# A change to a kernel

A Trainium2 kernel in raw Bass. Each change is traced through the code before it is run; then its result is given, and at the end why.

## The inputs

From the reference program:

~~~python
D_MODEL = 1024
BATCH = 1
SEQ = 256
DEPTH = 2
CHUNK = 64
Q_BLOCK = 128
LN_EPS = 1e-5
DEEPNORM_ALPHA = (2 * DEPTH) ** 0.25
DEEPNORM_BETA = (8 * DEPTH) ** -0.25
D_FF = 2816
FFN_RES = 0.5
H_A = 8
HD_A = 64
ROT_A = HD_A // 4
ROPE_THETA = 500000.0
A_W = H_A * 2 * HD_A
H_B = 16
P_B = 64
D_INNER = H_B * P_B
G_B = 2
N_B = 128
CONV_B = 4
CONV_DIM = D_INNER + 2 * G_B * N_B
H_C = 16
HD_C = 64
C_W = H_C * HD_C
N_BRANCH = 3
BR_W = 1024
_SEGMENTS = (A_W, A_W, A_W, D_INNER, CONV_DIM, H_B, C_W, C_W, C_W, N_BRANCH * D_MODEL)
SPLIT_POINTS = tuple(int(v) for v in np.cumsum(_SEGMENTS)[:-1])
N_IN = int(sum(_SEGMENTS))
DEPTH_2 = 1
D_MIX = D_MODEL
HEAD_DIM = 64
GDN_HEADS = (D_MIX // 2) // HEAD_DIM
GDN_WIDTH = GDN_HEADS * HEAD_DIM
CONV_K = 4
SWA_Q_HEADS = (D_MIX // 2) // HEAD_DIM
SWA_KV_HEADS = 2
SWA_GROUP = SWA_Q_HEADS // SWA_KV_HEADS
SWA_Q_WIDTH = SWA_Q_HEADS * HEAD_DIM
SWA_KV_WIDTH = SWA_KV_HEADS * HEAD_DIM
WINDOW = 128
BLOCK = 128
N_GROUPS = 4
def setup_inputs(seed=0):
    out = dict(first_inputs(seed))
    for name, value in second_inputs(seed + 1).items():
        if name != "x":
            out[name + "_2"] = value
    return out
def setup_inputs(seed=0):
    import zlib
    import numpy as np
    out = dict(_drawn_inputs(seed))
    spreads = {}
    factors = {'gate_bias': 8.0,
     'diff_lambda': 3.077,
     'diff_subln_g': 8.0,
     'ssm_conv_b': 7.289,
     'ssm_D': 8.0,
     'ssm_norm_g': 8.0,
     'b_ada_2': 4.749,
     'gdn_out_norm_2': 3.968,
     'q_norm_2': 8.0,
     'k_norm_2': 8.0,
     'sinks_2': 64.0,
     'b_group_2': 24.557,
     'b_router_2': 27.769}
    for name, (base, spread) in spreads.items():
        noise = np.random.default_rng([zlib.crc32(name.encode()), seed]).standard_normal(out[name].shape)
        drawn = base * np.exp(spread * noise) if base else spread * noise
        out[name] = jnp.asarray(drawn.astype(out[name].dtype))
    for name, factor in factors.items():
        out[name] = (out[name] * factor).astype(out[name].dtype)
    return out
~~~

## The kernel

This version passes the check below. Parts that the changes do not touch are left out, as marked.

~~~python
from contextlib import ExitStack
import numpy as np
import concourse.bass as bass
from concourse import mybir
F32 = mybir.dt.float32
F32R = mybir.dt.float32r
I32 = mybir.dt.int32
ACT = mybir.ActivationFunctionType
ALU = mybir.AluOpType
AX = mybir.AxisListType
P = 128
TT = 2
TOK = P * TT
D = 1024
# ... lines 15 to 21 left out
LN_EPS = 1e-5
RMS_EPS = 1e-6
NEG = -1e30
HA, HDA, ROT_A = 8, 64, 16
HB, PB, GB, NB, CONV = 16, 64, 2, 128, 4
# ... lines 27 to 33 left out
H2, HD2, KV2 = 8, 64, 2
# ... lines 35 to 44 left out
ADA_C, ADA_B = 8, 4
# ... lines 46 to 57 left out
ADA_LAYER = ADA_C + ADA_B
ADA_COLS = 6 * D // (LAYERS * ADA_LAYER)
CONSTS = {}
def shape_constants():
# ... lines 62 to 95 left out
SHAPE_CONSTANTS = shape_constants()
def build(nc, A, out, stop=99):
# ... lines 98 to 104 left out
    def sem(name):
        return ctx.enter_context(nc.semaphore(name))
    consts = sb("consts", [P, SHAPE_CONSTANTS.shape[1]])
# ... lines 108 to 115 left out
    small = sb("small", [P, 256])
    zrow = sb("zrow", [1, 512])
    merged = sb("merged", [P, TT, D])
    m1 = sb("m1", [P, 6144])
    work = sb("work", [P, 16384])
    vecs = sb("vecs", [P, 1536])
    ps = ctx.enter_context(nc.psum_tensor("ps", [P, 8, 512], F32))
    def const(name, rows=P):
        at, n = CONSTS[name]
        return consts[0:rows, at:at + n]
    ident = const("ident")
    def view(t, at, *dims):
        n = int(np.prod(dims))
        names = " ".join(f"d{i}" for i in range(len(dims)))
        return t[:, at:at + n].rearrange(f"p ({names}) -> p {names}", **{f"d{i}": d for i, d in enumerate(dims)})
    m2, m3, m4 = work[:, 0:6144], work[:, 6144:8192], work[:, 8192:11264]
    br = view(work, 11264, TT, D)
# ... lines 133 to 138 left out
    def bc(ap, shape):
        return ap.to_broadcast(shape) if not isinstance(shape, int) else ap.to_broadcast([shape])
# ... lines 141 to 150 left out
    pow_asked, pow_done = sem("pow_asked"), sem("pow_done")
# ... lines 152 to 159 left out
    class Block:
# ... lines 161 to 169 left out
        def split(self, q):
# ... lines 171 to 209 left out
    def load_columns(sp, b, w, col, n=512):
# ... lines 211 to 243 left out
        def pe(self, pe, l):
            for kp in range(4):
                for kk in range(2):
                    for t in range(TT):
                        k = 2 * kp + kk
                        at = kk * TOK + t * P
                        ins = pe.transpose(ps[:, kp, at:at + P], self.src[:, t, k * P:(k + 1) * P], ident)
                ins.then_inc(feat_turned, 1)
# ... lines 252 to 255 left out
        def dve(self, dve, l):
            for kp in range(4):
                dve.wait_ge(feat_rounded, turn(l, self.nth, kp))
                k = slice(2 * kp, 2 * kp + 2)
                nc.vector.tensor_tensor(self.dst[1][:, k, :], view_bank(kp, 2, TOK), self.dst[0][:, k, :], ALU.subtract)
    def view_bank(b, *dims):
        names = " ".join(f"d{i}" for i in range(len(dims)))
        n = int(np.prod(dims))
        return ps[:, b, 0:n].rearrange(f"p ({names}) -> p {names}", **{f"d{i}": d for i, d in enumerate(dims)})
# ... lines 265 to 270 left out
    class Gated:
# ... lines 272 to 274 left out
        def sp(self, sp, l):
            def unit(i, c):
# ... lines 277 to 284 left out
        def pe(self, pe, l):
# ... lines 286 to 315 left out
            def unit(i, c):
# ... lines 317 to 320 left out
        def act(self, act, l):
            def split(i, c):
# ... lines 323 to 335 left out
            def unit(i, c):
# ... lines 337 to 339 left out
        def dve(self, dve, l):
            def split(i, c):
# ... lines 342 to 359 left out
            def unit(i, c):
# ... lines 361 to 365 left out
    class Norm:
# ... lines 367 to 373 left out
        def dve(self, dve, l):
            st, mv = view(small, 0, TT, 2, 6), view(small, 24, TT, 2)
# ... lines 376 to 401 left out
        def pe(self, pe, l):
            pe.wait_ge(normed, l * 3 + (self.nth + 1))
            self.toT.pe(pe, l)
# ... lines 405 to 408 left out
    class Project:
        def __init__(self, q, before, blocks):
            self.q, self.before, self.blocks = q, before, blocks
        def sp(self, sp, l):
            for c, (kind, w, col, n, dst) in enumerate(self.blocks):
                load_columns(sp, Block(l, 0, self.q + c), w(l), col, n)
        def pe(self, pe, l):
            for c, (kind, w, col, n, dst) in enumerate(self.blocks):
                b = Block(l, 0, self.q + c)
                for part in range(2):
                    pe.wait_ge(copied[part], l * COPIED_LAYER + (self.before + c + 1))
                    bank = ps[:, 2 * (c % 2) + part, :]
                    if kind == "tok":
                        last = products(pe, bank, xT, part, b, n)
                    else:
                        for f in range(2):
                            at = (2 * part + f) * P
                            for k in range(KT):
                                if part == 0 and f == 0:
                                    await_parts(pe, b, k)
                                last = three(pe, bank[:, f * TOK:(f + 1) * TOK], [h[:, k, at:at + P] for h in (b.hi, b.lo)],
                                             [s[:, k, :] for s in xT], k == 0, k == KT - 1)
                    last.then_inc(blk, 1)
        def copy(self, eng, op, l, part, c):
            kind, w, col, n, dst = self.blocks[c]
            eng.wait_ge(blk, Block(l, 0, self.q + c).done(part))
            bank = 2 * (c % 2) + part
            src = ps[:, bank:bank + 1, 0:n] if kind == "tok" else view_bank(bank, 2, TOK)
# ... lines 437 to 443 left out
        def dve(self, dve, l):
            for c, (kind, w, col, n, dst) in enumerate(self.blocks):
                rest_of_block(dve, Block(l, 0, self.q + c), n)
                if c:
                    self.copy(dve, nc.vector.tensor_copy, l, 1, c - 1)
            self.copy(dve, nc.vector.tensor_copy, l, 1, len(self.blocks) - 1)
# ... lines 450 to 454 left out
    class ModulationPieces:
        rows_par, turned, cols_done = sem("ada_rows"), sem("ada_turned"), sem("ada_cols")
        used = sem("ada_used")
# ... lines 458 to 473 left out
        def sp(self, sp, l, which):
# ... lines 475 to 477 left out
        def pe(self, pe, l, i, c, bank):
            b = self.block(l, i, c)
            pe.wait_ge(wide_full[b.slot], b.landed)
            pe.wait_ge(self.used, l * ADA_LAYER + i * 2 + (c + 1))
            for k in range(KT):
                ins = pe.matmul(ps[:, bank, 0:ADA_COLS], cols2[:, k:k + 1].to_broadcast([P, P]), b.tile[:, k, 0:ADA_COLS], start=(k == 0), stop=(k == KT - 1))
            ins.then_inc(blk, 2)
        def act(self, act, n):
            act.sem_inc(wide_rounded, NR * n)
        def dve(self, dve, l, i, c, bank, diag):
            tiles = ADA_COLS // P
            dve.wait_ge(blk, self.block(l, i, c).done(1))
            nc.vector.tensor_tensor(diag, view_bank(bank, tiles, P), bc(ident.unsqueeze(1), [P, tiles, P]), ALU.mult).then_inc(self.used, 1)
            dve.drain()
            at = l * (ADA_LAYER * tiles) + i * (2 * tiles) + c * tiles
            nc.vector.tensor_reduce(mod_flat[:, bass.ds(at, tiles)], diag, AX.X, ALU.add).then_inc(wide_split, NR)
    pieces = ModulationPieces()
# ... lines 495 to 497 left out
    class DiffAttention:
        par = sem("a_par")
        lam_sum, lam_exp = sem("a_lam_sum"), sem("a_lam_exp")
# ... lines 501 to 505 left out
        out_done, out_copied = sem("a_out"), sem("a_out_copied")
        ready = sem("a_ready")
        qk = [view(m4, 768 * e, 2, TT, P) for e in range(2)]
        v = [view(m4, 768 * e + 512, TT, P) for e in range(2)]
        qT, kT = ([view(scratch, 1024 * e + 512 * j, 2, TOK)[0:HDA] for e in range(2)] for j in range(2))
        sm = [m2[:, 768 * e:768 * e + 768] for e in range(2)]
# ... lines 512 to 517 stand in the diff
        toT = ToFeatures(br, brT, 1)
        def load(self, pool, l):
            pool.dma_start(self.subln, A["diff_subln_g"][bass.ds(l, 1), :].partition_broadcast(P)).then_inc(self.par, 16)
            pool.dma_start(vecs[:, 128:384], A["diff_lambda"].rearrange("l a d -> l (a d)")[bass.ds(l, 1), :].partition_broadcast(P)).then_inc(self.par, 16)
        def pool(self, pool, l):
            pool.wait_ge(self.roped, l + 1)
            carry(pool)
            with pool.Fori(0, HA // 2) as i:
# ... lines 526 to 531 left out
                for e in range(2):
                    pool.wait_ge(self.out_done, n + (e + 1))
                    nc.gpsimd.tensor_copy(self.v[e], qkv_a[:, 2, :, bass.ds(i * (2 * P) + e * P, P)]).then_inc(self.v_staged, 1)
            pool.wait_ge(pow_asked, power(l, 1))
            nc.gpsimd.tensor_tensor(self.st[:, 32:48], self.st[:, 16:32], const("minus_half")[:, 0:16], ALU.pow).then_inc(pow_done, 1)
        def pe(self, pe, l):
            with pe.Fori(0, HA // 2) as i:
                n = l * HA + i * 2
                for e in range(2):
                    pe.wait_ge(self.qk_staged, n + (e + 1))
                    pe.wait_ge(self.out_copied, n + (e + 1))
# ... lines 543 to 571 left out
            pe.wait_ge(self.ready, l + 1)
            self.toT.pe(pe, l)
        def act(self, act, l):
            act.wait_ge(self.lam_sum, l + 1)
            nc.scalar.activation(self.st[:, 52:54], self.st[:, 50:52], ACT.Exp).then_inc(self.lam_exp, 1)
            with act.Fori(0, HA // 2) as i:
                n = l * HA + i * 2
                for e in range(2):
                    act.wait_ge(self.turned, n * 2 + (2 * e + 4))
                    nc.scalar.mul(self.qT[e], view_bank(2 * e, 2, TOK)[0:HDA], HDA ** -0.5).then_inc(self.qT_done, 1)
                for e in range(2):
                    act.wait_ge(self.masked, n + (e + 1))
                    at = 0
                    for t in range(TT):
                        keys = (t + 1) * P
                        for m in range(2):
                            c = 2 * t + m
                            ins = nc.scalar.activation(self.sm[e][:, at:at + keys], self.sm[e][:, at:at + keys], ACT.Exp,
                                                       bias=self.hs[e][:, c:c + 1], accum_out=self.hs[e][:, 4 + c:5 + c])
                            at += keys
                    ins.then_inc(self.exped, 1)
                for e in range(2):
                    act.wait_ge(self.w_turned, n + (e + 1))
                    nc.scalar.copy(self.wT[e], view_bank(2 * e, 3, P)).then_inc(self.wT_done, 1)
# ... lines 596 to 614 stand in the diff
                a, b = maps[:, :, :, 0:half], maps[:, :, :, half:ROT_A]
                cos, sin = (bc(const(c)[:, t * half:(t + 1) * half].unsqueeze(1).unsqueeze(1), [P, 2, 16, half]) for c in ("cos_a", "sin_a"))
                ac, bs, bcs, as_ = (view(m3, 256 + 256 * (4 * t + i), 2, 16, half) if 4 * t + i < 7 else view(m2, 4096, 2, 16, half) for i in range(4))
# ... lines 618 to 621 left out
                dve.drain()
                V.tensor_tensor(a, ac, bs, ALU.subtract)
# ... lines 624 to 629 stand in the diff
                n = l * HA + i * 2
                for e in range(2):
                    dve.wait_ge(self.turned, n * 2 + (2 * e + 5))
                    V.tensor_copy(self.kT[e], view_bank(2 * e + 1, 2, TOK)[0:HDA]).then_inc(self.kT_done, 1)
                for e in range(2):
# ... lines 635 to 641 left out
                    V.tensor_reduce(self.hs[e][:, 2:4], s1[e], AX.X, ALU.max, negate=True).then_inc(self.masked, 1)
                for e in range(2):
# ... lines 644 to 651 left out
                    V.scalar_tensor_tensor(out=w[:, 0:P], in0=s0[e][:, 1, :], scalar=hs[:, 13:14], in1=w[:, 0:P], op0=ALU.mult, op1=ALU.add)
                    V.scalar_tensor_tensor(out=w[:, P:3 * P], in0=s1[e][:, 1, :], scalar=hs[:, 15:16], in1=w[:, P:3 * P],
# ... lines 654 to 672 stand in the diff
    gate_row = m1[0:1, 1024:2048]
    class Merge:
# ... lines 675 to 679 left out
        def sp(self, sp, l):
# ... lines 681 to 689 left out
        def pe(self, pe, l):
            for j, b in enumerate(self.blocks(l)):
                for t in range(TT):
                    bank = ps[:, 2 * j + t, :]
                    if j % 2 == 0:
                        products(pe, bank, brT, t, b).then_inc(blk, 1)
                    else:
                        if j == 1 and t == 0:
                            pe.wait_ge(gate_par, l * 48 + (self.nth + 1) * 16)
                            carry(pe)
                        pe.matmul(bank, const("ones", 1), gate_row[:, (j // 2) * 512:(j // 2 + 1) * 512], start=True, stop=False)
                        products(pe, bank, xT, t, b, start=False).then_inc(blk, 1)
# ... lines 702 to 711 left out
        def dve(self, dve, l):
            blocks = self.blocks(l)
            for b in blocks:
                rest_of_block(dve, b)
            for c in range(2):
                cols = slice(c * 512, (c + 1) * 512)
                for t in range(TT):
                    dve.wait_ge(blk, blocks[2 * c].done(t))
                    dve.wait_ge(gate_done, l * 12 + (self.nth * 4 + 2 * c + t + 1))
                    dst = merged[:, t, cols] if self.nth == 0 else self.gates[:, t, :]
                    ins = nc.vector.tensor_tensor(dst, self.gates[:, t, :], ps[:, 4 * c + t, :], ALU.mult)
                if self.nth:
                    dve.drain()
                    ins = nc.vector.tensor_tensor(merged[:, :, cols], merged[:, :, cols], self.gates, ALU.add)
                ins.then_inc(half_added, 1)
# ... lines 727 to 731 left out
    class StickBreaking:
# ... lines 733 to 735 left out
        out_done, ready = sem("c_out"), sem("c_ready")
        qk = [view(m4, 768 * g, 2, TOK) for g in range(2)]
        v = [view(m4, 768 * g + 512, TT, P) for g in range(2)]
        diag = view(work, 9728, 2, ADA_COLS // P, P)
# ... lines 740 to 803 left out
        def dve(self, dve, l):
            V = nc.vector
            with dve.Fori(0, HC // 4) as i:
                n = l * (HC // 2) + i * 2
                for g in range(2):
                    z = self.z[g]
                    dve.wait_ge(self.scored, n + (g + 3))
                    V.scalar_tensor_tensor(out=z, in0=ps[:, 4 * g:4 * g + 2, 0:384], scalar=HDC ** -0.5,
                                           in1=bc(const("stick_add").unsqueeze(1), [P, 2, 384]), op0=ALU.mult, op1=ALU.add)
                    dve.drain()
                    V.scalar_tensor_tensor(out=self.ab[g], in0=z, scalar=-1.0, in1=z, op0=ALU.mult, op1=ALU.max).then_inc(self.absed, 1)
                for g in range(2):
                    dve.wait_ge(self.logged, n + (g + 1))
                    V.scalar_tensor_tensor(out=self.sp_[g], in0=self.z[g], scalar=0.0, in1=self.lg[g], op0=ALU.max, op1=ALU.add).then_inc(self.stay, 1)
                pieces.dve(dve, l, i, 0, 3, self.diag[:, 0])
                for g in range(2):
                    dve.wait_ge(self.summed, n + (g + 1))
                    V.tensor_tensor(self.a[g], self.z[g], ps[:, 4 * g:4 * g + 2, 0:384], ALU.subtract).then_inc(self.shifted, 1)
                pieces.dve(dve, l, i, 1, 7, self.diag[:, 1])
            self.toT.dve(dve, l)
# ... lines 824 to 830 left out
    class Convolve:
        first, added, done = sem("conv_first"), sem("conv_added"), sem("conv_done")
# ... lines 833 to 844 left out
        def dve(self, dve, l):
            for g in range(CONV_GROUPS):
                dve.wait_ge(self.first, l * CONV_GROUPS + (g + 1))
                for j in range(1, CONV):
                    for c in self.group(g):
                        nc.vector.scalar_tensor_tensor(out=self.dst[:, c, :], in0=self.src[:, c, j:j + TOK], scalar=self.tap(j, c),
                                                       in1=self.dst[:, c, :], op0=ALU.mult, op1=ALU.add)
                    dve.drain()
                dve.sem_inc(self.added, 1)
# ... lines 854 to 858 left out
    class Scan:
        par, pad, cw_turned, cw_done = sem("b_par"), sem("b_pad"), sem("b_cw_turned"), sem("b_cw")
# ... lines 861 to 864 left out
        ready = sem("b_ready")
# ... lines 866 to 876 left out
        tab = view(small, 64, 5, HB)
        st = small[:, 144:208]
        sums = view(small, 208, TT, GB, 2)
        sq = view(m1, 2048, TT, 256)
        diag = view(m1, 5200, 2, ADA_COLS // P, P)
        e, w = ([view(at[0], at[1] + 1536 * n, 3, 4, P) for at in ((m4, 0), (work, 0))] for n in range(2))
        toT = ToFeatures(br, brT, 3)
        def load(self, pool, l):
            pool.dma_start(self.norm_g, A["ssm_norm_g"][bass.ds(l, 1), :].partition_broadcast(P)).then_inc(self.par, 16)
            for dst, name in ((self.dt_bias, "ssm_dt_bias"), (self.a_log, "ssm_A_log"), (self.d_skip, "ssm_D")):
                pool.dma_start(dst, A[name][bass.ds(l, 1), :].partition_broadcast(P)).then_inc(self.par, 16)
            taps = CT * CONV
            pool.dma_start(self.raw[0:taps], layer_of(A["ssm_conv_w"], l).rearrange("j (c p) -> (j c) p", p=P)).then_inc(self.par, 16)
            pool.dma_start(self.raw[taps:taps + CT], A["ssm_conv_b"][bass.ds(l, 1), :].rearrange("z (c p) -> (z c) p", p=P)).then_inc(self.par, 16)
            nc.gpsimd.memset(xbc[:, :, 0:CONV - 1], 0.0)
        def pool(self, pool, l):
            pool.wait_ge(pow_asked, power(l, 2))
            nc.gpsimd.tensor_tensor(self.st[:, 8:12], self.st[:, 4:8], const("minus_half")[:, 0:4], ALU.pow).then_inc(pow_done, 1)
        def pe(self, pe, l):
            n_par = CT * (CONV + 1)
# ... lines 897 to 902 stand in the diff
            pe.matmul(ps[:, 6, 2 * HB:3 * HB], const("ones"), self.tab[:, 0, :], start=True, stop=True).then_inc(self.cum, 1)
            for t in range(TT):
                for c in range(8):
                    if t == 0 and c % 4 == 0:
                        pe.wait_ge(self.convolve.done, l * CONV_GROUPS + (c // 4 + 1))
# ... lines 908 to 913 stand in the diff
                ins = pe.matmul(ps[:, 4 + g, TOK:384], b_[:, P:TOK], c_[:, P:TOK], start=True, stop=True)
            ins.then_inc(self.cb, 1)
# ... lines 916 to 934 left out
            spread(1)
            for q in range(self.QUADS):
# ... lines 937 to 943 stand in the diff
        def act(self, act, l):
# ... lines 945 to 952 left out
            nc.scalar.activation(self.st[:, 0:32], self.st[:, 0:32], ACT.Ln, bias=1.0).then_inc(self.dt_log, 1)
# ... lines 954 to 964 left out
        def dve(self, dve, l):
            V = nc.vector
            dve.wait_ge(self.par, l * 96 + 96)
# ... lines 968 to 977 left out
            V.scalar_tensor_tensor(out=self.tab[:, 0:2, :], in0=self.dtv, scalar=-1.0, in1=bc(self.a_log.unsqueeze(1), [P, TT, HB]),
                                   op0=ALU.mult, op1=ALU.mult).then_inc(self.decay_done, 1)
            dve.wait_ge(self.cum, l + 1)
# ... lines 981 to 986 stand in the diff
                                bc(self.dtv[:, t, :].unsqueeze(2), [P, HB, PB]), ALU.mult)
            dve.wait_ge(self.cb, l + 1)
            for g in range(GB):
                c3 = view_bank(4 + g, 3, P)
# ... lines 991 to 994 left out
            dve.sem_inc(self.table_done, 1)
# ... lines 996 to 1002 left out
            def weights(q):
                dve.wait_ge(self.exped, l * self.QUADS + (q + 1))
                c_b = self.cbm[:, q // 2, :].rearrange("p (b n) -> p b n", b=3)
                V.tensor_tensor(self.w[q % 2], self.e[q % 2], bc(c_b.unsqueeze(2), [P, 3, 4, P]), ALU.mult).then_inc(self.weighed, 1)
# ... lines 1007 to 1018 left out
            for t in range(TT):
                heads = self.xs[:, t, :].rearrange("p (h d) -> p h d", d=PB)
                V.tensor_tensor(heads, heads, bc(self.d_skip.unsqueeze(2), [P, HB, PB]), ALU.mult)
            for q in range(self.QUADS):
                weights(q)
# ... lines 1024 to 1030 stand in the diff
            dve.drain()
            V.tensor_reduce(self.st[:, 0:4], self.sums.rearrange("p t g k -> p (t g) k"), AX.X, ALU.add)
            dve.drain()
            V.tensor_scalar(self.st[:, 4:8], self.st[:, 0:4], float(GB) / D, LN_EPS, ALU.mult, ALU.add).then_inc(pow_asked, 1)
# ... lines 1035 to 1040 left out
            ins.then_inc(self.ready, 1)
            self.toT.dve(dve, l)
    class OutProduct:
        def __init__(self, q, w):
            self.q, self.w = q, w
        def sp(self, sp, l):
            for c in range(2):
                load_columns(sp, Block(l, 0, self.q + c), self.w(l), c * 512)
        def pe(self, pe, l):
            for c in range(2):
                for t in range(TT):
                    products(pe, ps[:, 2 * t + c, :], brT, t, Block(l, 0, self.q + c)).then_inc(blk, 1)
# ... lines 1053 to 1055 left out
        def dve(self, dve, l):
            for c in range(2):
                rest_of_block(dve, Block(l, 0, self.q + c))
    class TurnMerged:
        toT = ToFeatures(merged, brT, 4)
        def pe(self, pe, l):
            self.toT.pe(pe, l)
        def act(self, act, l):
            self.toT.act(act, l)
        def dve(self, dve, l):
            self.toT.dve(dve, l)
# ... lines 1067 to 1098 left out
    def load_second(pool):
        for dst, name in ((a_log2, "a_log_2"), (dt_bias2, "dt_bias_2"), (out_norm2, "gdn_out_norm_2"), (q_norm2, "q_norm_2"),
                          (k_norm2, "k_norm_2"), (sinks2, "sinks_2"), (router_b[:, 0:GROUPS], "b_group_2"), (router_b[:, GROUPS:], "b_router_2")):
            pool.dma_start(dst, A[name].partition_broadcast(P)).then_inc(cols_par, 16)
        for dst, name in ((router_w[:, :, 0:GROUPS], "w_group_2"), (router_w[:, :, GROUPS:], "w_router_2")):
            pool.dma_start(dst, A[name].rearrange("z (k p) n -> p (z k) n", p=P)).then_inc(cols_par, 16)
        for t in range(TT):
            pool.dma_start(pos_i[:, t:t + 1], A["positions_2"][:, t * P:(t + 1) * P].rearrange("b p -> p b")).then_inc(cols_par, 16)
    COLS_PAR = 16 * 12
    class Modulation:
        done, spread = sem("mod_done"), sem("mod_spread")
        def pe(self, pe, l):
            pe.wait_ge(self.done, 1)
            for g in range(2):
                for k in range(KT):
                    ins = pe.matmul(ps[:, 2 * g + k // 4, (k % 4) * P:(k % 4 + 1) * P], mod[:, 2 + 3 * g, k:k + 1].to_broadcast([P, P]), ident,
                                    start=True, stop=True)
            ins.then_inc(self.spread, 1)
# ... lines 1117 to 1120 left out
        def dve(self, dve, l):
            V = nc.vector
            V.tensor_tensor(mod_flat, mod_flat, cols2[:, KT:7 * KT], ALU.add)
            dve.drain()
            dve.sem_inc(self.done, 1)
            for g in range(2):
# ... lines 1127 to 1132 stand in the diff
        def add_gated(self, dve, gate):
            for t in range(TT):
                acc = ps[:, 2 * t:2 * t + 2, :].rearrange("p a b -> p (a b)")
                nc.vector.tensor_tensor(merged[:, t, :], gates2[:, gate, :], acc, ALU.mult)
            dve.drain()
            nc.vector.tensor_tensor(x[:], x[:], merged[:], ALU.add)
            dve.drain()
        def dve(self, dve, l):
# ... lines 1141 to 1150 stand in the diff
                ins = V.tensor_scalar(merged[:, t, :], x[:, t, :], small[:, 4 + t:5 + t], None, ALU.mult)
            ins.then_inc(normed, 1)
            for kp in range(4):
                k = slice(2 * kp, 2 * kp + 2)
                dve.wait_ge(feat_rounded, turn(L2, self.turn, kp))
                V.tensor_copy(xT[0][:, k, :], self.h[:, k, :])
                dve.drain()
                V.tensor_tensor(xT[1][:, k, :], self.h[:, k, :], xT[0][:, k, :], ALU.subtract)
        def pool(self, pool, l):
            pool.wait_ge(pow_asked, power(L2, self.power))
            nc.gpsimd.tensor_tensor(small[:, 4:6], small[:, 2:4], const("minus_half")[:, 0:2], ALU.pow).then_inc(pow_done, 1)
        def pe(self, pe, l):
            pe.wait_ge(normed, L2 * 3 + self.g + 1)
            for kp in range(4):
                for kk in range(2):
                    for t in range(TT):
                        k, at = 2 * kp + kk, kk * TOK + t * P
# ... lines 1168 to 1173 stand in the diff
                                           bias=mod[:, 3 * self.g, k:k + 1], scale=scales[:, self.g, k:k + 1])
                if k % 2:
# ... lines 1176 to 1181 left out
    proj_2 = Project(Q_P2, 0, [("feat", w_2, W2["qkv"] + c * 512, 512, lambda part, c=c: xbc[:, c * 4 + part * 2:c * 4 + part * 2 + 2, CONV - 1:])
                               for c in range(3)]
                     + [("tok", w_2, W2["z"], 512, lambda part: z_2[:, part:part + 1, :]),
                        ("tok", w_2, W2["ab"], 2 * H2, lambda part: ab_2[:, part:part + 1, :]),
                        ("tok", w_2, W2["sq"], 512, lambda part: q_s[:, part:part + 1, :]),
                        ("tok", w_2, W2["skv"], 256, lambda part: kv_s[:, part:part + 1, :])])
    class DeltaRule:
# ... lines 1189 to 1195 stand in the diff
        u0, u0_done, wT_done, state, state_done = (sem(f"g_{n}") for n in ("u0", "u0_done", "wT_done", "state", "state_done"))
        vnew, vnew_done, out_done = sem("g_vnew"), sem("g_vnew_done"), sem("g_out")
# ... lines 1198 to 1202 left out
        q_, k_, v_ = tok[:, :, 0:G2W], tok[:, :, G2W:2 * G2W], tok[:, :, 2 * G2W:]
        vb, kd, kg = (view(m1, 2048 + 1024 * n, TT, G2W) for n in range(3))
        kb, qg = (view(work, 1024 * n, TT, G2W) for n in range(2))
# ... lines 1206 to 1211 left out
        st, stn = ([view(work, 8192 + 512 * e + 256 * n, 4, HD2)[0:HD2] for e in range(2)] for n in range(2))
# ... lines 1213 to 1215 left out
        tab = view(small, 0, 6, TT, H2)
        sp_ = view(small, 96, TT, H2)
# ... lines 1218 to 1229 stand in the diff
            n_par = CT * CONV
            pe.wait_ge(self.par, 16)
            pe.transpose(ps[:, 7, 0:n_par], self.raw, ident[0:n_par, 0:n_par]).then_inc(self.cw_turned, 1)
            pe.wait_ge(self.decay, 1)
            g2 = self.tab[:, 0].rearrange("p t h -> p (t h)")
            pe.matmul(ps[:, 6, 0:16], const("upto"), g2, start=True, stop=True)
            pe.matmul(ps[:, 6, 16:32], const("ones"), g2, start=True, stop=True).then_inc(self.cum, 1)
# ... lines 1237 to 1242 left out
            head = lambda ap, t, e, h: ap[:, t, (4 * e + h) * HD2:(4 * e + h + 1) * HD2]
            heads = [(t, h) for t in range(TT) for h in range(4)]
            for e in range(2):
                pe.wait_ge(self.scaled, 1)
                if e:
                    pe.wait_ge(self.splitT, 2)
# ... lines 1249 to 1253 left out
                ins.then_inc(self.split, 1)
            for e in range(2):
                pe.wait_ge(self.splitT, 4)
# ... lines 1257 to 1294 left out
                pe.wait_ge(self.lt1_done, LEVELS * 2 + e - 3)
                update(e, False)
# ... lines 1297 to 1302 stand in the diff
                ins.then_inc(self.u0, 1)
            for e in range(2):
                pe.wait_ge(self.u0_done, e + 1)
                for h in range(4):
                    ins = pe.matmul(ps[0:HD2, 4 * e + 2, cols(h)], head(self.kd, 0, e, h), self.vn[e][:, h, :], start=True, stop=True)
# ... lines 1308 to 1324 left out
        def act(self, act, l):
# ... lines 1326 to 1363 left out
            act.sem_inc(self.copied, 1)
        def dve(self, dve, l):
# ... lines 1366 to 1377 left out
            V.scalar_tensor_tensor(out=self.tab[:, 0], in0=a, scalar=-1.0, in1=bc(self.anu.unsqueeze(1), [P, TT, H2]), op0=ALU.mult, op1=ALU.mult).then_inc(self.decay, 1)
# ... lines 1379 to 1384 left out
            dve.sem_inc(self.cums, 1)
            dve.wait_ge(self.tok_done, 1)
            sq = view(m3, 0, TT, 16, HD2)
# ... lines 1388 to 1393 left out
            V.tensor_scalar(self.ss, self.ss, RMS_EPS, None, ALU.add).then_inc(pow_asked, 1)
# ... lines 1395 to 1398 left out
            V.tensor_scalar(r2[:, :, 0:H2], r2[:, :, 0:H2], HD2 ** -0.5, None, ALU.mult)
            dve.drain()
            for t in range(TT):
# ... lines 1402 to 1411 stand in the diff
            for e in range(2):
                dve.wait_ge(self.split, e + 1)
# ... lines 1414 to 1419 stand in the diff
                    t, h = divmod(s, 4)
                    ins = V.tensor_scalar(self.e[e][:, s, :], ps[:, t, h * P:(h + 1) * P], self.tab[:, 1, t, 4 * e + h:4 * e + h + 1], 0.0, ALU.subtract, ALU.min)
                ins.then_inc(self.seg, 1)
                dve.wait_ge(self.dec, e + 1)
                V.tensor_tensor(self.e[e], self.e[e], bc(const("upto").unsqueeze(1), [P, 8, P]), ALU.mult)
# ... lines 1425 to 1431 left out
            def copy_lt(e):
                V.tensor_copy(self.LT[e][:, 4:8, :], view_bank(4 * e + 1, 4, P)).then_inc(self.lt1_done, 1)
            def next_level(e, mask):
                V.tensor_tensor(self.LmT[e], self.mT[e], bc(mask, [P, 8, P]), ALU.mult)
                dve.drain()
                dve.sem_inc(self.level, 1)
# ... lines 1438 to 1473 left out
            sq = view(m3, 0, TT, G2W)
# ... lines 1475 to 1489 left out
    class WindowAttention:
        roped, angles_done, trig_done = sem("s_roped"), sem("s_angles"), sem("s_trig")
        turned, qT_done, kT_done, scored, masked, exped = (sem(f"s_{n}") for n in ("turned", "qT", "kT", "scored", "masked", "exped"))
        weighed, w_turned, wT_done, out_done, ready = (sem(f"s_{n}") for n in ("weighed", "w_turned", "wT", "out", "ready"))
        HEADS = H2 + KV2
        qk = view(m2, 0, TT, HEADS, HD2)
        sq = view(m3, 0, TT, HEADS, HD2)
# ... lines 1497 to 1599 left out
        def dve(self, dve, l):
            V = nc.vector
            heads = lambda ap: ap.rearrange("p t (h d) -> p t h d", d=HD2)
# ... lines 1603 to 1676 left out
        def pe(self, pe, l):
            for t in range(TT):
                for k in range(KT):
                    for j in range(2):
                        stat = xT[j][:, k, t * P:(t + 1) * P].bitcast(F32)
                        ins = pe.matmul(ps[:, 4, t * ROUTE:(t + 1) * ROUTE], stat, router_w[:, k, :], start=(k == 0 and j == 0),
                                        stop=(k == KT - 1 and j == 1))
            ins.then_inc(self.logits_done, 1)
# ... lines 1685 to 1752 left out
        def dve(self, dve, l):
            mod_ffn.add_gated(dve, 1)
    last = Last()
    SECOND = [modulation, mod_mix, proj_2, delta, window, out_2, mod_ffn, router, experts, last]
    in_par, consts_par = sem("in_par"), sem("consts_par")
# ... lines 1758 to 1760 left out
    block = ctx.enter_context(nc.Block())
    @block.sync
# ... lines 1763 to 1769 stand in the diff
            pieces.sp(sp, l, range(ADA_C))
            for phase in (merge_c, proj_b):
                phase.sp(sp, l)
            pieces.sp(sp, l, range(ADA_C, ADA_LAYER))
# ... lines 1774 to 1777 left out
        sp.wait_ge(phase_left, (LAYERS * PHASES + len(SECOND) + 1) * 4)
        sp.dma_start(out.rearrange("b (t p) d -> p (b t) d", p=P), x[:]).then_inc(stored, 16)
        sp.wait_ge(stored, 16)
    @block.tensor
    def _(pe):
        pe.sem_inc(blk, BLK0)
        pe.sem_inc(dn, DN0)
        pe.sem_inc(hid_turned, 2)
        for s in (diff.out_done, stick.out_done, stick.scored):
            pe.sem_inc(s, 2)
        pe.sem_inc(diff.turned, 3)
# ... lines 1789 to 1802 left out
    def _(act):
        pieces.load(act)
        act.sem_inc(copied[0], 2)
# ... lines 1806 to 1817 left out
    def _(dve):
        dve.sem_inc(hid_done, 2)
        dve.sem_inc(hidT_done, 2)
        dve.sem_inc(wide_split, WS0)
        dve.sem_inc(down_split, DS0)
        dve.sem_inc(copied[1], 2)
        dve.sem_inc(diff.out_copied, 2)
        dve.sem_inc(pieces.used, 2)
# ... lines 1826 to 1834 left out
            leave(dve, LAYERS * PHASES + n + 1)
    @block.gpsimd
# ... lines 1837 to 1842 stand in the diff
            for n, phase in enumerate(LAYER):
                if phase is ffn1:
# ... lines 1845 to 1882 left out
~~~

## The check

Each version is built for the chip and then run in the instruction-level simulator with its race detector on. The run must end, and the outputs must be finite and agree with the reference within bounds. A version can fail by a data race, a semaphore race, a deadlock, NaN or inf, wrong values, a read of memory that it has not written, or a refusal by the build. The simulator fills memory that was never written with NaN and refuses most reads of bytes that still belong to an earlier tile.

## Change 1, to the kernel above

~~~diff
--- before.py
+++ after.py
@@ -512,6 +512,8 @@
         w = [m2[:, 1536 + 384 * e:1920 + 384 * e] for e in range(2)]
         wT = [view(m2, 2304 + 384 * e, 3, P) for e in range(2)]
         st = m2[:, 3072:3136]
+        squares = st[:, 0:16]
+        sq = [view(m2, 3200 + 256 * e, TT, P) for e in range(2)]
         hs = [m2[:, 3136 + 16 * e:3152 + 16 * e] for e in range(2)]
         subln = vecs[:, 0:2 * HDA]
         lam4 = view(vecs, 128, 4, HDA)
@@ -596,19 +598,6 @@
             self.toT.act(act, l)
         def dve(self, dve, l):
             V, st = nc.vector, self.st
-            dve.wait_ge(self.par, l * 32 + 32)
-            pr = view(m3, 0, 2, HDA)
-            V.tensor_tensor(pr, self.lam4[:, 0:4:2, :], self.lam4[:, 1:4:2, :], ALU.mult)
-            dve.drain()
-            V.tensor_reduce(st[:, 50:52], pr, AX.X, ALU.add).then_inc(self.lam_sum, 1)
-            V.tensor_copy(st[:, 56:57], const("lam_init")[:, bass.ds(l, 1)])
-            V.tensor_copy(st[:, 57:58], const("one_minus_lam")[:, bass.ds(l, 1)])
-            dve.drain()
-            V.tensor_scalar(self.subln, self.subln, st[:, 57:58], None, ALU.mult)
-            dve.wait_ge(self.lam_exp, l + 1)
-            V.tensor_tensor(st[:, 54:55], st[:, 53:54], st[:, 52:53], ALU.subtract)
-            dve.drain()
-            V.tensor_tensor(st[:, 55:56], st[:, 54:55], st[:, 56:57], ALU.subtract)
             half = ROT_A // 2
             for t in range(TT):
                 maps = qkv_a[:, 0:2, t, :].rearrange("p j (m d) -> p j m d", d=HDA)
@@ -624,6 +613,19 @@
                 V.tensor_tensor(b, bcs, as_, ALU.add)
             dve.drain()
             dve.sem_inc(self.roped, 1)
+            dve.wait_ge(self.par, l * 32 + 32)
+            pr = view(m3, 0, 2, HDA)
+            V.tensor_tensor(pr, self.lam4[:, 0:4:2, :], self.lam4[:, 1:4:2, :], ALU.mult)
+            dve.drain()
+            V.tensor_reduce(st[:, 50:52], pr, AX.X, ALU.add).then_inc(self.lam_sum, 1)
+            V.tensor_copy(st[:, 56:57], const("lam_init")[:, bass.ds(l, 1)])
+            V.tensor_copy(st[:, 57:58], const("one_minus_lam")[:, bass.ds(l, 1)])
+            dve.drain()
+            V.tensor_scalar(self.subln, self.subln, st[:, 57:58], None, ALU.mult)
+            dve.wait_ge(self.lam_exp, l + 1)
+            V.tensor_tensor(st[:, 54:55], st[:, 53:54], st[:, 52:53], ALU.subtract)
+            dve.drain()
+            V.tensor_tensor(st[:, 55:56], st[:, 54:55], st[:, 56:57], ALU.subtract)
             mask = const("chunk_add")
             s0, s1 = ([sm[:, a:b].rearrange("p (m k) -> p m k", m=2) for sm in self.sm] for a, b in ((0, 256), (256, 768)))
             with dve.Fori(0, HA // 2) as i:
@@ -654,19 +656,19 @@
                                            op0=ALU.mult, op1=ALU.add).then_inc(self.mixed, 1)
                 for e in range(2):
                     dve.wait_ge(self.out_done, n + (e + 3))
-                    V.tensor_copy(br[:, :, bass.ds(i * (2 * P) + e * P, P)], view_bank(2 * e + 1, TT, P)).then_inc(self.out_copied, 1)
-            dve.drain()
-            heads = br[:].rearrange("p t (h e) -> p (t h) e", e=P)
-            sq = view(m3, 0, TT * HA, P)
-            V.tensor_tensor(sq, heads, heads, ALU.mult)
-            dve.drain()
-            V.tensor_reduce(st[:, 0:16], sq, AX.X, ALU.add)
-            dve.drain()
-            V.tensor_scalar(st[:, 16:32], st[:, 0:16], 1.0 / P, LN_EPS, ALU.mult, ALU.add).then_inc(pow_asked, 1)
+                    V.tensor_copy(br[:, :, bass.ds(i * (2 * P) + e * P, P)], view_bank(2 * e + 1, TT, P))
+                    dve.drain()
+                    V.tensor_tensor(self.sq[e], view_bank(2 * e + 1, TT, P), br[:, :, bass.ds(i * (2 * P) + e * P, P)], ALU.mult).then_inc(self.out_copied, 1)
+                    dve.drain()
+                    V.tensor_reduce(self.squares[:, bass.ds(i * 4 + 2 * e, 2)], self.sq[e], AX.X, ALU.add)
+            dve.drain()
+            V.tensor_scalar(st[:, 16:32], self.squares, 1.0 / P, LN_EPS, ALU.mult, ALU.add).then_inc(pow_asked, 1)
             dve.wait_ge(pow_done, power(l, 1))
-            V.tensor_tensor(heads, heads, bc(st[:, 32:48].unsqueeze(2), [P, TT * HA, P]), ALU.mult)
-            dve.drain()
-            V.tensor_tensor(heads, heads, bc(self.subln.unsqueeze(1), [P, TT * HA, P]), ALU.mult).then_inc(self.ready, 1)
+            for h in range(HA):
+                for t in range(TT):
+                    head = br[:, t, h * P:(h + 1) * P]
+                    ins = V.scalar_tensor_tensor(out=head, in0=head, scalar=st[:, 32 + 2 * h + t:33 + 2 * h + t], in1=self.subln, op0=ALU.mult, op1=ALU.mult)
+            ins.then_inc(self.ready, 1)
             self.toT.dve(dve, l)
     gate_done, half_added = sem("branch_gate"), sem("branch_added")
     gate_par = sem("gate_par")
@@ -897,6 +899,8 @@
             pe.wait_ge(self.par, l * 96 + 96)
             carry(pe)
             pe.transpose(ps[:, 7, 0:n_par], self.raw, ident[0:n_par, 0:n_par]).then_inc(self.cw_turned, 1)
+            for c in range(2):
+                pieces.pe(pe, l, 0, ADA_C + c, 4 + c)
             pe.wait_ge(self.decay_done, l + 1)
             d = self.tab[:, 0:2, :].rearrange("p t h -> p (t h)")
             pe.matmul(ps[:, 6, 0:2 * HB], const("upto"), d, start=True, stop=True)
@@ -908,6 +912,7 @@
                     ins = pe.transpose(ps[:, 2 * t + c // 4, (c % 4) * P:(c % 4 + 1) * P], self.conv[:, c, t * P:(t + 1) * P], ident)
                 ins.then_inc(self.turned, 1)
             pe.wait_ge(self.convolve.done, l * CONV_GROUPS + CONV_GROUPS)
+            pe.wait_ge(pieces.used, l * ADA_LAYER + (ADA_C + 4))
             for g in range(GB):
                 b_, c_ = self.conv[:, 8 + g, :], self.conv[:, 10 + g, :]
                 pe.matmul(ps[:, 4 + g, 0:TOK], b_[:, 0:P], c_, start=True, stop=True)
@@ -937,7 +942,8 @@
                 if q + 2 < self.QUADS:
                     pe.wait_ge(self.seg, l * self.QUADS + (q + 1))
                     spread(q + 2)
-                pieces.pe(pe, l, 0, ADA_C + q, 6 + q % 2)
+                if q < 2:
+                    pieces.pe(pe, l, 0, ADA_C + 2 + q, 6 + q)
                 outputs(q)
             pe.wait_ge(self.ready, l + 1)
             self.toT.pe(pe, l)
@@ -981,6 +987,8 @@
             V.tensor_copy(self.tab[:, 2:4, :], view_bank(6, 3, HB)[:, 0:2, :])
             dve.drain()
             V.tensor_tensor(self.tab[:, 4, :], self.tab[:, 2, :], view_bank(6, 3, HB)[:, 2, :], ALU.subtract)
+            for c in range(2):
+                pieces.dve(dve, l, 0, ADA_C + c, 4 + c, self.diag[:, c])
             dve.wait_ge(self.xs_done, l + 1)
             for t in range(TT):
                 V.tensor_tensor(self.xdt[:, t, :].rearrange("p (h d) -> p h d", d=PB), self.xs[:, t, :].rearrange("p (h d) -> p h d", d=PB),
@@ -1024,7 +1032,8 @@
                 dve.drain()
                 if q + 2 < self.QUADS:
                     exponents(q + 2)
-                pieces.dve(dve, l, 0, ADA_C + q, 6 + q % 2, self.diag[:, q % 2])
+                if q < 2:
+                    pieces.dve(dve, l, 0, ADA_C + 2 + q, 6 + q, self.diag[:, q])
                 if q:
                     finish(q - 1)
             finish(self.QUADS - 1)
@@ -1127,6 +1136,7 @@
                 V.scalar_tensor_tensor(out=scales[:, g, :], in0=mod[:, 1 + 3 * g, :], scalar=1.0, in1=cols2[:, (7 + g) * KT:(8 + g) * KT],
                                        op0=ALU.add, op1=ALU.mult)
     class Modulate:
+        added, squared = sem("mod_added"), sem("mod_squared")
         h = view(m2, 0, KT, TOK)
         def __init__(self, g, power, turn):
             self.g, self.power, self.turn = g, power, turn
@@ -1141,10 +1151,9 @@
             V = nc.vector
             if self.g:
                 self.add_gated(dve, 0)
-            V.tensor_tensor(merged[:], x[:], x[:], ALU.mult)
-            dve.drain()
-            V.tensor_reduce(small[:, 0:2], merged[:], AX.X, ALU.add)
-            dve.drain()
+            if self.g:
+                dve.sem_inc(self.added, 1)
+            dve.wait_ge(self.squared, self.g + 1)
             V.tensor_scalar(small[:, 2:4], small[:, 0:2], 1.0 / D, RMS_EPS, ALU.mult, ALU.add).then_inc(pow_asked, 1)
             dve.wait_ge(pow_done, power(L2, self.power))
             for t in range(TT):
@@ -1168,6 +1177,11 @@
                         ins = pe.transpose(ps[:, kp, at:at + P], merged[:, t, k * P:(k + 1) * P], ident)
                 ins.then_inc(feat_turned, 1)
         def act(self, act, l):
+            if self.g:
+                act.wait_ge(self.added, 1)
+            for t in range(TT):
+                ins = nc.scalar.activation(self.h.rearrange("p k n -> p (k n)")[:, t * D:(t + 1) * D], x[:, t, :], ACT.Square, accum_out=small[:, t:t + 1])
+            ins.then_inc(self.squared, 1)
             for k in range(KT):
                 act.wait_ge(feat_turned, turn(L2, self.turn, k // 2))
                 ins = nc.scalar.activation(self.h[:, k, :], ps[:, k // 2, (k % 2) * TOK:(k % 2 + 1) * TOK], ACT.Identity,
@@ -1189,7 +1203,7 @@
         par, cw_turned, cw_done = sem("g_par"), sem("g_cw_turned"), sem("g_cw")
         turned, tok_done = sem("g_turned"), sem("g_tok")
         ab_abs, ab_log, decay, cum, cums, exps = (sem(f"g_{n}") for n in ("ab_abs", "ab_log", "decay", "cum", "cums", "exps"))
-        scaled, split, splitT = sem("g_scaled"), sem("g_split"), sem("g_splitT")
+        unit, scaled, scaled2, split, splitT = (sem(f"g_{n}") for n in ("unit", "scaled", "scaled2", "split", "splitT"))
         gram, seg, dec, mats = sem("g_gram"), sem("g_seg"), sem("g_dec"), sem("g_mats")
         level, lt, upd = sem("g_level"), sem("g_lt"), sem("g_upd")
         lt0_done, lt1_done = sem("g_lt0_done"), sem("g_lt1_done")
@@ -1218,12 +1232,21 @@
         ss, rs_ = small[:, 112:144], small[:, 144:176]
         gend = view(small, 176, TT, H2)
         anu = small[:, 192:200]
+        def multiples(self, eng, which):
+            for dst, src, f in which:
+                for t in range(TT):
+                    heads = [ap[:, t, :].rearrange("p (h d) -> p h d", d=HD2) for ap in (dst, src)]
+                    eng.tensor_tensor(heads[0], heads[1], bc(self.tab[:, f, t, :].unsqueeze(2), [P, H2, HD2]), ALU.mult)
         def load(self, pool, l):
             pool.dma_start(self.raw, A["conv_w_2"].rearrange("z j (c p) -> (z j c) p", p=P)).then_inc(self.par, 16)
             nc.gpsimd.memset(xbc[:, :, 0:CONV - 1], 0.0)
         def pool(self, pool, l):
             pool.wait_ge(pow_asked, power(L2, 1))
             nc.gpsimd.tensor_tensor(self.rs_, self.ss, const("minus_half")[:, 0:32], ALU.pow).then_inc(pow_done, 1)
+            pool.wait_ge(self.unit, 1)
+            self.multiples(nc.gpsimd, ((self.vb, self.v_, 2), (self.kg, self.k_, 4), (self.kd, self.k_, 5)))
+            pool.drain()
+            pool.sem_inc(self.scaled2, 1)
             pool.wait_ge(pow_asked, power(L2, 2))
             nc.gpsimd.tensor_tensor(self.rs_[:, 0:16], self.ss[:, 0:16], const("minus_half")[:, 0:16], ALU.pow).then_inc(pow_done, 1)
         def pe(self, pe, l):
@@ -1297,6 +1320,7 @@
             cols = lambda h: slice(h * HD2, (h + 1) * HD2)
             for e in range(2):
                 pe.wait_ge(self.level, LEVELS * 2 + e + 1)
+                pe.wait_ge(self.scaled2, 1)
                 for h in range(4):
                     pe.matmul(ps[:, 4 * e, cols(h)], self.Tt[e][:, h, :], head(self.vb, 0, e, h), start=True, stop=True)
                     ins = pe.matmul(ps[0:HD2, 4 * e + 1, h * P:(h + 1) * P], head(self.kg, 1, e, h), self.Tt[e][:, 4 + h, :], start=True, stop=True)
@@ -1402,10 +1426,8 @@
                 qk = self.tok[:, t, 0:1024].rearrange("p (h d) -> p h d", d=HD2)
                 V.tensor_tensor(qk, qk, bc(r2[:, t, :].unsqueeze(2), [P, 16, HD2]), ALU.mult)
             dve.drain()
-            for dst, src, f in ((self.kb, self.k_, 2), (self.qg, self.q_, 3), (self.vb, self.v_, 2), (self.kg, self.k_, 4), (self.kd, self.k_, 5)):
-                for t in range(TT):
-                    heads = [ap[:, t, :].rearrange("p (h d) -> p h d", d=HD2) for ap in (dst, src)]
-                    V.tensor_tensor(heads[0], heads[1], bc(self.tab[:, f, t, :].unsqueeze(2), [P, H2, HD2]), ALU.mult)
+            dve.sem_inc(self.unit, 1)
+            self.multiples(V, ((self.kb, self.k_, 2), (self.qg, self.q_, 3)))
             dve.drain()
             dve.sem_inc(self.scaled, 1)
             big = lambda b: ps[:, b:b + 2, :].rearrange("p a (h n) -> p (a h) n", n=P)
@@ -1414,6 +1436,7 @@
                 V.tensor_copy(self.kbT[e], big(2)[0:HD2])
                 V.tensor_copy(self.qT[e], big(4)[0:HD2]).then_inc(self.splitT, 1)
             lev = consts[:, CONSTS["level1"][0]:CONSTS["level1"][0] + LEVELS * P].rearrange("p (v n) -> p v n", n=P)
+            dve.wait_ge(self.scaled2, 1)
             for e in range(2):
                 dve.wait_ge(self.gram, e + 1)
                 for s in range(8):
@@ -1763,7 +1786,6 @@
     def _(sp):
         sp.dma_start(ident, A["shape_constants"][:, 0:P]).then_inc(in_par, 16)
         sp.dma_start(x[:], A["x"].rearrange("b (t p) d -> p (b t) d", p=P)).then_inc(in_par, 16)
-        sp.dma_start(consts[:, P:], A["shape_constants"][:, P:]).then_inc(consts_par, 16)
         with sp.Fori(0, LAYERS) as l:
             for phase in (ffn1, proj_a, merge_a, proj_c):
                 phase.sp(sp, l)
@@ -1837,6 +1859,7 @@
     def _(pool):
         pool.wait_ge(in_par, 32)
         leave(pool, 0)
+        pool.dma_start(consts[:, P:], A["shape_constants"][:, P:]).then_inc(consts_par, 16)
         pool.wait_ge(consts_par, 16)
         carry(pool)
         with pool.Fori(0, LAYERS) as l:
~~~

### Trace

1. Hunks in order.
- DiffAttention: new views `squares` = st 0:16 and `sq` = m2 3200:3712.
- Its dve: the lambda block moves behind `roped`. Squares are taken per head from banks 1 and 3, `out_copied` moves, and the final scaling runs per head.
- Scan: pieces 8, 9 go to banks 4, 5 early; pieces 10, 11 go to banks 6, 7 in trips q=0, 1. There is a new `pieces.used` wait before `cb`.
- Modulate: the sum of squares moves to ACT, with `added` and `squared`.
- DeltaRule: vb, kg, kd move to Pool, with `unit` and `scaled2`.
- The constants DMA moves from SP to Pool.

2. Space of `sq` in m2. sm takes 0:1536, w 1536:2304, wT 2304:3072, st 3072:3136, hs 3136:3168. `sq[0]` is 3200:3456 and `sq[1]` 3456:3712. The rotary temporary starts at 4096. No printed buffer overlaps.

3. Lambda block after rope. Does `pr` (m3 0:128) hit rope temporaries? Those start at m3 256, and a drain stands before `roped`. Can it deadlock? ACT waits `lam_sum` first, then Exp, `lam_exp`; DVE raises `lam_sum` with only `par` behind it, and Pool's loads do not need DVE's lambda. Pool and PE may already stage and transpose, touching m4 and PSUM. ACT writes qT into `scratch` only after its `lam_sum` wait, and `lam_sum` fires on the reduce that reads `pr`, so even a shared area would be ordered.

4. `st[:, 55:56]` is now written with no drain before the Fori. Who reads it first? Its reader is among lines 644 to 651, left out. In front of it stand the kT copies, the score masking, and the reduce raising `masked`. That reduce reads what the masking just wrote, a same-engine read-after-write that the Trainium skill's VectorE page says needs a wait or similar, so a drain is expected there. The printed chain supports this; the line itself is hidden.

5. Per-head squares. `out_done` starts at 2, so n+e+3 asks for output n+e+1. For i=0, e=0: bank 1 is copied to br, drained, multiplied by br into `sq[0]`, then `out_copied` rises. The multiply has one PSUM input and one SBUF input, which is legal. PE may rewrite bank 1 only after `out_copied`, now on the last PSUM reader. A drain follows, then the reduce to columns 4i+2e, two wide. i=0,e=0 gives 0:2; i=2,e=1 gives 10:12; i=3,e=1 gives 14:16. That is column 2h+t for h=2i+e. All 16 are written before the drain and `tensor_scalar`.

6. Final scaling reads st 32+2h+t; h=7, t=1 gives 47, inside Pool's 32:48 output, and the layout matches step 5. `subln` is [P,128], the same as head. It was written long before with drains between. `ready` rides on the last instruction of a FIFO engine. The next rewrite of `sq[e]` follows its reduce by a whole trip.

7. Scan counts. `used` starts at 2 and twelve rise per layer. Piece 8 waits 12l+9, meaning 7 pieces done; piece 9 waits 12l+10, meaning 8 done. Both are met by stick's eight. Piece 10 waits 12l+11 and piece 11 waits 12l+12, met by pieces 8 and 9. The new wait before `cb` is 12l+12, that is ten done, pieces 0 to 9, so both DVE reads of banks 4 and 5 have ended before `cb` writes them.

8. Deadlock in Scan? PE: raw transpose, pieces 8, 9, wait `decay_done`, then `cum`. DVE: `decay_done`, wait `cum`, tab copies, pieces 8 and 9. DVE's piece work needs only `blk`, already raised. PE's transposes go to banks 0 to 3 meanwhile. PE's `used` wait needs DVE past `cum`, which PE has already raised. There is no cycle. Piece order and `blk`, `wide_split` totals (four pieces) are unchanged, so slot counts hold.

9. Banks 6, 7 in the loop. In q=0, 1 the banks are the ones used before. Piece 10 in bank 6 follows `used` of piece 8, after DVE read tab out of bank 6. If `outputs` shared bank 6, the old q=2 piece could overwrite output 0 before `finish(0)`, with only `used` of the q=0 piece waited for; so outputs evidently lie elsewhere. The lines of `outputs` and `spread` are left out.

10. `self.diag` (m1 5200:5712) is now written earlier, before `xs_done`. Is something live there? The Scan and conv buffer placements (lines 824 to 830, 866 to 876) are left out. If `raw` were there, PE transposed it before the `blk` increments DVE waits for. Any other overlap cannot be judged from printed lines; this remains a risk.

11. Modulate. g=0: `squared` reaches 1, wait 1. g=1: reaches 2, wait 2. `added` rises once, only for g=1, after the x update and drain in `add_gated`, and ACT waits for it. The Square output covers `h` 0:2048 in two pieces of 1024, in m2, contiguous. ACT rewrites `h` after `feat_turned`, which lies behind `squared`, the pow and the transposes. `accum_out` gives small 0:2 as [P,1] each, read after the wait. The function and operands suit ScalarE. `merged` is untouched by ACT.

12. DeltaRule. DVE drains, then `unit`; Pool reads tab 2, 4, 5, k_ and v_, and writes m1 2048:5120, all SBUF float32, which GpSimd may touch. DVE read the same tab entries at this point before, so their producers are ordered ahead of it, and through `unit` ahead of Pool. Pool's order: pow 1, `unit`, multiples, drain, `scaled2`, pow 2. `unit` follows `pow_done`, so there is no cycle.

13. Who reads or overwrites early? vb and kg: PE waits `scaled2` before u0; kd comes later on PE. kb and qg stay under `scaled`. DVE waits `scaled2` before writing `self.e`. Before that wait DVE writes kbT and qT, and ACT may copy kT; their addresses are left out (1198 to 1211), so an overlap with k_ or v_ is an open question. The printed wait closes every later DVE write.

14. Constants DMA. Pool issues it after `leave(pool, 0)` and waits `consts_par` 16 at once. Earlier the other engines could also pass `leave` before the constants landed, so nothing is newly exposed: `ident` comes from the first DMA under `in_par`. Single DMA, single increment of 16. Four more semaphores against the 256 on the core, of which some are reserved: the total cannot be formed.

15. Weighing. No printed line shows a race, cycle or wrong index. The riskiest accesses are Pool's reads of k_ and v_ beside kbT/qT writes, closed for later DVE writes by `dve.wait_ge(self.scaled2, 1)`, and the early `diag` write. The banks 4 and 5 are closed by the wait on `ADA_C + 4`. The forecast is a pass, with residual risk in hidden buffer placements.

Verdict before the run: it passes the check (chance of passing: 77 in 100).

### Result

The version passed the check.

## Why change 1 passed

A near version failed with a data race:

~~~text
RaceCondition: Single-core race (core 0)
WRITE(work) without proper synchronization with prior op READ(work) which is Pool instruction #172, but this WRITE is only synchronized with Pool instructions through #171.
Prior Instruction I-11896 :  PL TensorTensor wait:S[g_unit]>=1 out=[dt.float32@m1_set+2048:[[6144, 128], [1, 512]]] in=[dt.float32@work_set+4096:[[16384, 128], [1, 512]], dt.float32@small_set+32:[[256, 128], [1, 8], [0, 64]]] op=AluOpType.mult 
[cut]
~~~

From that version to this one:

~~~diff
--- before.py
+++ after.py
@@ -1437,4 +1437,5 @@
                 V.tensor_copy(self.qT[e], big(4)[0:HD2]).then_inc(self.splitT, 1)
             lev = consts[:, CONSTS["level1"][0]:CONSTS["level1"][0] + LEVELS * P].rearrange("p (v n) -> p v n", n=P)
+            dve.wait_ge(self.scaled2, 1)
             for e in range(2):
                 dve.wait_ge(self.gram, e + 1)
~~~

The easiest place to break was the handover of `vb`, `kg` and `kd` to Pool. Before, `V` did all five products, so DVE queue order and `dve.drain()` stood between the reads of `v_` and later DVE writes to `work`. Now Pool reads after `pool.wait_ge(self.unit, 1)`, while DVE goes on.

The near version lacks only `dve.wait_ge(self.scaled2, 1)` before the loop that writes `self.e[e]`. Its message names the Pool read I-11896: output `m1_set+2048` is `self.vb` at t=0, input `work_set+4096` is `self.v_`, and `small_set+32` is `self.tab[:, 2, 0]`. The later write is synchronized with Pool only through #171, likely the pow that raises `pow_done`. The writer is cut from the message.

`gram` does not cover Pool: in the printed lines PE waits for `scaled2` only later, before the `u0` products. With the wait restored, every Pool product has drained before `pool.sem_inc(self.scaled2, 1)`, so the write is ordered. The rule comes from the message, and the Trainium skill's overview agrees: engines run in parallel and unsynchronized access to one memory is a hazard. The near version on a chip: not run.

The trace in hindsight. The forecast was right. Step 13 decided it: it named `scaled2` before `self.e` as the closing line, and the near run confirms what that line holds back. Step 4 (the reader of `st[:, 55:56]`), step 9 (the banks of `outputs`), step 10 (`self.diag` on `m1`) and the `kbT`/`qT` doubt in step 13 rested on left-out lines or inference. The passing run reported no race on any of them. The message places `v_` at t=0 at `work` 4096, which the trace had no printed line to learn.

To carry over. When part of one engine's work moves to another, list every later write by the old engine over the inputs the moved work still reads, and require a wait on its completion semaphore, or on an engine that has itself waited for it, before the first one. A consumer's wait on a third engine does not order that write, unless that engine had itself waited for the moved work before it signalled.
